# Ordering of repeated vector-engine writes in the mixer phase, the source of the initial sum-buffer credits, and the width of the head-statistic square root

A Trainium2 kernel in raw Bass, reviewed for correctness before it was run.

## The reference

~~~python
import jax, jax.numpy as jnp
from jax import lax
import numpy as np
D_MODEL = 2048
BATCH = 1
SEQ = 256
DEPTH = 1
HEAD_DIM = 128
RET_HEADS = (D_MODEL // 2) // HEAD_DIM
ATT_Q_HEADS = (D_MODEL // 2) // HEAD_DIM
ATT_KV_HEADS = ATT_Q_HEADS // 4
RET_WIDTH = RET_HEADS * HEAD_DIM
ATT_WIDTH = ATT_Q_HEADS * HEAD_DIM
KV_WIDTH = ATT_KV_HEADS * HEAD_DIM
MIX_WIDTH = RET_WIDTH + ATT_WIDTH
IN_WIDTH = 4 * RET_WIDTH + ATT_WIDTH + 2 * KV_WIDTH
D_FF = 256 * ((8 * D_MODEL // 3 + 255) // 256)
CHUNK = 128
WINDOW = 128
ROPE_THETA = 500000.0
ROPE_DIM = HEAD_DIM // 4
RET_THETA = 10000.0
EPS = 1e-6
kernel_name = "hybrid_retention_swa_sink_macaron"
def rms_norm(x, g):
    xf = x.astype(jnp.float32)
    y = xf * lax.rsqrt(jnp.mean(xf * xf, axis=-1, keepdims=True) + EPS)
    return (y * g.astype(jnp.float32)).astype(x.dtype)
def rope_tables(seq_len, dim, theta):
    inv = theta ** (-jnp.arange(0, dim, 2, dtype=jnp.float32) / dim)
    ang = jnp.arange(seq_len, dtype=jnp.float32)[:, None] * inv[None, :]
    ang = jnp.concatenate([ang, ang], axis=-1)
    return jnp.cos(ang), jnp.sin(ang)
def apply_rotary(x, cos, sin):
    c = cos[None, :, None, :].astype(x.dtype)
    s = sin[None, :, None, :].astype(x.dtype)
    x1, x2 = jnp.split(x, 2, axis=-1)
    return x * c + jnp.concatenate([-x2, x1], axis=-1) * s
def swiglu(h, w_gate, w_up, w_down):
    return (jax.nn.silu(h @ w_gate) * (h @ w_up)) @ w_down
def retention(q, k, v):
    B, S, H, d = q.shape
    dv = v.shape[-1]
    nc = S // CHUNK
    q = q.astype(jnp.float32)
    k = k.astype(jnp.float32) * (d ** -0.5)
    v = v.astype(jnp.float32)
    log_g = jnp.log1p(-jnp.exp2(-5.0 - jnp.arange(H, dtype=jnp.float32)))
    pos = jnp.arange(CHUNK, dtype=jnp.float32)
    diff = pos[:, None] - pos[None, :]
    intra_decay = jnp.where(diff[None] >= 0,
                            jnp.exp(jnp.maximum(diff, 0.0)[None] * log_g[:, None, None]), 0.0)
    qc = q.reshape(B, nc, CHUNK, H, d)
    kc = k.reshape(B, nc, CHUNK, H, d)
    vc = v.reshape(B, nc, CHUNK, H, dv)
    scores = jnp.einsum('bcnhd,bcmhd->bchnm', qc, kc) * intra_decay
    intra = jnp.einsum('bchnm,bcmhe->bcnhe', scores, vc)
    k_tail = jnp.exp((CHUNK - 1.0 - pos)[:, None] * log_g[None, :])
    chunk_kv = jnp.einsum('bcmhd,bcmhe->bchde', kc * k_tail[:, :, None], vc)
    chunk_decay = jnp.exp(CHUNK * log_g)[None, :, None, None]
    def step(state, kv):
        return state * chunk_decay + kv, state
    _, prev = lax.scan(step, jnp.zeros((B, H, d, dv), jnp.float32), jnp.moveaxis(chunk_kv, 1, 0))
    prev = jnp.moveaxis(prev, 0, 1)
    q_head = jnp.exp((pos + 1.0)[:, None] * log_g[None, :])
    cross = jnp.einsum('bcnhd,bchde->bcnhe', qc * q_head[:, :, None], prev)
    return (intra + cross).reshape(B, S, H, dv)
def sliding_window_sink_attention(q, k, v, sinks):
    B, S, Hq, d = q.shape
    Hkv = k.shape[2]
    G = Hq // Hkv
    nb = S // WINDOW
    qb = q.reshape(B, nb, WINDOW, Hkv, G, d)
    kb = k.reshape(B, nb, WINDOW, Hkv, d)
    vb = v.reshape(B, nb, WINDOW, Hkv, d)
    shift = lambda t: jnp.concatenate([jnp.zeros_like(t[:, :1]), t[:, :-1]], axis=1)
    kk = jnp.concatenate([shift(kb), kb], axis=2)
    vv = jnp.concatenate([shift(vb), vb], axis=2)
    s = jnp.einsum('bnqhgd,bnkhd->bnhgqk', qb, kk).astype(jnp.float32) * (d ** -0.5)
    blk = jnp.arange(nb)[:, None, None]
    qi = jnp.arange(WINDOW)[None, :, None]
    kj = jnp.arange(2 * WINDOW)[None, None, :]
    rel = WINDOW + qi - kj
    kpos = (blk - 1) * WINDOW + kj
    mask = (rel >= 0) & (rel < WINDOW) & (kpos >= 0)
    s = jnp.where(mask[None, :, None, None], s, jnp.finfo(jnp.float32).min)
    sink_col = jnp.broadcast_to(sinks.astype(jnp.float32).reshape(1, 1, Hkv, G, 1, 1),
                                s.shape[:-1] + (1,))
    p = jax.nn.softmax(jnp.concatenate([s, sink_col], axis=-1), axis=-1)[..., :-1]
    o = jnp.einsum('bnhgqk,bnkhd->bnqhgd', p.astype(v.dtype), vv)
    return o.reshape(B, S, Hq * d)
def setup_inputs(seed: int = 0) -> dict:
    key = jax.random.key(seed)
    ks = jax.random.split(key, 16)
    f32 = jnp.float32
    nrm = lambda k, shape, scale: jax.random.normal(k, shape, f32) * scale
    gain = lambda k, shape: 1.0 + 0.02 * jax.random.normal(k, shape, f32)
    return {
        "x": jax.random.normal(ks[0], (BATCH, SEQ, D_MODEL), f32),
        "ffn1_norm": gain(ks[1], (DEPTH, D_MODEL)),
        "ffn1_w_gate": nrm(ks[2], (DEPTH, D_MODEL, D_FF), D_MODEL ** -0.5),
        "ffn1_w_up": nrm(ks[3], (DEPTH, D_MODEL, D_FF), D_MODEL ** -0.5),
        "ffn1_w_down": nrm(ks[4], (DEPTH, D_FF, D_MODEL), D_FF ** -0.5),
        "mix_norm": gain(ks[5], (DEPTH, D_MODEL)),
        "w_in": nrm(ks[6], (DEPTH, D_MODEL, IN_WIDTH), D_MODEL ** -0.5),
        "q_norm": gain(ks[7], (DEPTH, HEAD_DIM)),
        "k_norm": gain(ks[8], (DEPTH, HEAD_DIM)),
        "attn_sinks": nrm(ks[9], (DEPTH, ATT_Q_HEADS), 1.0),
        "w_out": nrm(ks[10], (DEPTH, MIX_WIDTH, D_MODEL), MIX_WIDTH ** -0.5),
        "ffn2_norm": gain(ks[11], (DEPTH, D_MODEL)),
        "ffn2_w_gate": nrm(ks[12], (DEPTH, D_MODEL, D_FF), D_MODEL ** -0.5),
        "ffn2_w_up": nrm(ks[13], (DEPTH, D_MODEL, D_FF), D_MODEL ** -0.5),
        "ffn2_w_down": nrm(ks[14], (DEPTH, D_FF, D_MODEL), D_FF ** -0.5),
    }
def reference(x, ffn1_norm, ffn1_w_gate, ffn1_w_up, ffn1_w_down, mix_norm, w_in, q_norm, k_norm,
              attn_sinks, w_out, ffn2_norm, ffn2_w_gate, ffn2_w_up, ffn2_w_down):
    B, S, _ = x.shape
    cos_a, sin_a = rope_tables(S, ROPE_DIM, ROPE_THETA)
    cos_r, sin_r = rope_tables(S, HEAD_DIM, RET_THETA)
    split_at = [RET_WIDTH, 2 * RET_WIDTH, 3 * RET_WIDTH, 4 * RET_WIDTH,
                4 * RET_WIDTH + ATT_WIDTH, 4 * RET_WIDTH + ATT_WIDTH + KV_WIDTH]
    for l in range(DEPTH):
        h = rms_norm(x, ffn1_norm[l])
        x = x + 0.5 * swiglu(h, ffn1_w_gate[l], ffn1_w_up[l], ffn1_w_down[l])
        h = rms_norm(x, mix_norm[l])
        z = h @ w_in[l]
        q_r, k_r, v_r, g_r, q_a, k_a, v_a = jnp.split(z, split_at, axis=-1)
        q_r = apply_rotary(q_r.reshape(B, S, RET_HEADS, HEAD_DIM), cos_r, sin_r)
        k_r = apply_rotary(k_r.reshape(B, S, RET_HEADS, HEAD_DIM), cos_r, sin_r)
        v_r = v_r.reshape(B, S, RET_HEADS, HEAD_DIM)
        y_r = retention(q_r, k_r, v_r)
        y_r = y_r * lax.rsqrt(jnp.mean(y_r * y_r, axis=-1, keepdims=True) + EPS)
        y_r = (jax.nn.silu(g_r.astype(jnp.float32)) * y_r.reshape(B, S, RET_WIDTH)).astype(x.dtype)
        q_a = rms_norm(q_a.reshape(B, S, ATT_Q_HEADS, HEAD_DIM), q_norm[l])
        k_a = rms_norm(k_a.reshape(B, S, ATT_KV_HEADS, HEAD_DIM), k_norm[l])
        q_a = jnp.concatenate([apply_rotary(q_a[..., :ROPE_DIM], cos_a, sin_a), q_a[..., ROPE_DIM:]], axis=-1)
        k_a = jnp.concatenate([apply_rotary(k_a[..., :ROPE_DIM], cos_a, sin_a), k_a[..., ROPE_DIM:]], axis=-1)
        v_a = v_a.reshape(B, S, ATT_KV_HEADS, HEAD_DIM)
        y_a = sliding_window_sink_attention(q_a, k_a, v_a, attn_sinks[l])
        x = x + jnp.concatenate([y_r, y_a.astype(x.dtype)], axis=-1) @ w_out[l]
        h = rms_norm(x, ffn2_norm[l])
        x = x + 0.5 * swiglu(h, ffn2_w_gate[l], ffn2_w_up[l], ffn2_w_down[l])
    return x
_drawn_inputs = setup_inputs
def setup_inputs(seed=0):
    import zlib
    import numpy as np
    out = dict(_drawn_inputs(seed))
    spreads = {}
    factors = {'ffn1_norm': 5.308,
     'mix_norm': 3.346,
     'q_norm': 8.0,
     'k_norm': 8.0,
     'attn_sinks': 95.372,
     'ffn2_norm': 7.962}
    for name, (base, spread) in spreads.items():
        noise = np.random.default_rng([zlib.crc32(name.encode()), seed]).standard_normal(out[name].shape)
        drawn = base * np.exp(spread * noise) if base else spread * noise
        out[name] = __import__('jax').numpy.asarray(drawn.astype(out[name].dtype))
    for name, factor in factors.items():
        out[name] = (out[name] * factor).astype(out[name].dtype)
    return out
~~~

## The kernel before

This version failed with a data race:

~~~text
RaceCondition: Single-core race (core 0)
WRITE(nst) without proper synchronization with prior op WRITE(nst) which is DVE instruction #1, but this WRITE is only synchronized with DVE instructions through #0.
Prior Instruction I-4327 : DVE Memset out=[dt.float32@nst_set:[[8, 128], [1, 1]]] mode=Const constant=0  update:S[sum_room]++1
Current Instruction I-4332 : DVE TensorReduce wait:S[squared]>=8 out=[dt.float32@nst_set:[[8, 128], [1, 2]]] in=[dt.float32@ssq_set:[[8, 128], [4, 2], [1, 4]]] op=AluOpType.add axis=AxisListType.X  update:S[chain]++1
~~~

Parts that the change does not touch are left out, as marked.

~~~python
from contextlib import ExitStack
import concourse.bass as bass
from concourse import mybir
F32 = mybir.dt.float32
F32R = mybir.dt.float32r
ACT = mybir.ActivationFunctionType
ALU = mybir.AluOpType
AX_X = mybir.AxisListType.X
P = 128
EPS = 1e-6
NEG = -1e30
D_MODEL = 2048
SEQ = 256
D_FF = 5632
HD = 128
ROPE = 32
NTOK = SEQ // P
UW = 512
KT = UW // P
KG = D_MODEL // UW
NG = D_MODEL // UW
CH = D_FF // UW
HEADS = UW // HD
RAW = 4
SPLIT = 3
LEAD = SPLIT - 1
MIX = [("in", "kv", 5120), ("in", "qa0", 4096), ("in", "qa1", 4608),
# ... lines 28 to 30 left out
CHUNK_OF = {name: s for s, (_, name, _) in enumerate(MIX)}
OUTS = [name for kind, name, _ in MIX if kind == "out"]
FFN_UNITS = CH * (2 * KG + NG)
MIX_UNITS = 4 * len(MIX)
FIRST = {"ffn1": 0, "mix": FFN_UNITS, "ffn2": FFN_UNITS + MIX_UNITS}
UNITS = 2 * FFN_UNITS + MIX_UNITS
WORK = ["T ka", "T qa0", "S1 a0", "S0 a0", "PT1 a0", "PT0 a0", "PV a0", "T qa1", "S1 a1", "S0 a1",
        "T qr0", "PT1 a1", "PT0 a1", "PV a1", "T kr0", "R1 r0", "R0 r0", "Y r0", "TY r0",
        "T qr1", "T kr1", "R1 r1", "R0 r1", "Y r1", "TY r1"]
ROWS = ["ka", "qa0", "P1 a0", "P0 a0", "qa1", "qr0", "P1 a1", "P0 a1", "kr0", "y r0", "qr1", "kr1", "y r1"]
STATS = ["ka", "qa0", "qa1", "y r0", "y r1"]
Z_VECTOR = ["kv", "qa0", "qa1", "qr0", "kr0", "qr1", "kr1"]
Z_SCALAR = ["vr0", "gr0", "vr1", "gr1"]
AFTER = {3: ["ka"], 5: ["T ka"], 7: ["qa0"], 9: ["T qa0"], 10: ["S1 a0"], 11: ["S0 a0"],
         13: ["PT1 a0", "qa1"], 14: ["PT0 a0"], 15: ["PV a0", "qr0"], 16: ["T qa1"], 17: ["S1 a1"],
         18: ["S0 a1"], 19: ["T qr0", "kr0"], 20: ["PT1 a1"], 21: ["PT0 a1"], 22: ["PV a1"],
         23: ["T kr0", "vr0"], 24: ["R1 r0"], 25: ["R0 r0"], 26: ["Y r0"], 31: ["gr0"], 33: ["TY r0"],
         35: ["qr1"], 37: ["T qr1"], 39: ["kr1"], 41: ["T kr1"], 42: ["R1 r1"], 43: ["R0 r1"],
         47: ["vr1"], 48: ["Y r1"], 51: ["gr1"], 53: ["TY r1"]}
C_ID, C_COS, C_SIN, C_COSA, C_SINA, C_MASK = 0, 128, 384, 640, 704, 768
C_ALL = 1024
def build(nc, x, gains, ffn, w_in, w_out, q_norm, k_norm, sinks, consts, decay, out):
    with ExitStack() as ctx:
        def sb(name, shape, dt=F32):
            return ctx.enter_context(nc.sbuf_tensor(name, shape, dt))
        def sem(name):
            return ctx.enter_context(nc.semaphore(name))
        raw = sb("raw", [P, RAW, KT, UW])
        w_hi = sb("w_hi", [P, SPLIT, KT, UW], F32R)
        w_lo = sb("w_lo", [P, SPLIT, KT, UW], F32R)
        xs = sb("xs", [P, NTOK, D_MODEL])
        hT_hi = sb("hT_hi", [P, KG, KT * SEQ], F32R)
        hT_lo = sb("hT_lo", [P, KG, KT * SEQ], F32R)
        aT_hi = sb("aT_hi", [P, 2, KT * SEQ], F32R)
        aT_lo = sb("aT_lo", [P, 2, KT * SEQ], F32R)
        gate_s = sb("gate_s", [P, NTOK * UW])
        act_s = sb("act_s", [P, NTOK * UW])
        table = sb("table", [P, D_MODEL])
        rows = sb("rows", [P, 2, NTOK * UW])
        square = sb("square", [P, NTOK * UW])
        kaT = sb("kaT", [P, 2, SEQ])
        qT = sb("qT", [P, HEADS, SEQ])
        krT = sb("krT", [P, HEADS, SEQ])
        s1 = sb("s1", [P, HEADS, SEQ])
        s0 = sb("s0", [P, HEADS, P])
        t1 = sb("t1", [P, 2 * HEADS, P])
        t0 = sb("t0", [P, HEADS, P])
        va = sb("va", [P, NTOK, 2 * HD])
        vr = sb("vr", [P, NTOK, UW])
        const = sb("const", [P, C_ALL])
        qgain = sb("qgain", [P, HD])
        kgain = sb("kgain", [P, HD])
        sink = sb("sink", [P, 2 * HEADS])
        ssq = sb("ssq", [P, NTOK, NG])
        nst = sb("nst", [P, 4 * NTOK])
        hst = sb("hst", [P, 4, 2 * HEADS])
        sst = sb("sst", [P, 8, HEADS])
        banks = ctx.enter_context(nc.psum_tensor("banks", [P, 8, UW], F32))
        x_landed = [sem(f"x_landed{n}") for n in range(NG)]
        table_landed = sem("table_landed")
        const_landed = sem("const_landed")
        raw_landed = [sem(f"raw_landed{s}") for s in range(RAW)]
        hi_done = sem("hi_done")
        lo_done = sem("lo_done")
        unit_done = sem("unit_done")
        squared = sem("squared")
        mean_ready = sem("mean_ready")
        root_ready = sem("root_ready")
        normed = sem("normed")
        hT_raw = sem("hT_raw")
        hT_hi_done = sem("hT_hi_done")
        hT_lo_done = sem("hT_lo_done")
        silu_done = sem("silu_done")
        act_ready = sem("act_ready")
        aT_raw = sem("aT_raw")
        aT_hi_done = sem("aT_hi_done")
        aT_lo_done = sem("aT_lo_done")
        mT_hi_done = sem("mT_hi_done")
        half_done = sem("half_done")
        sum_room = sem("sum_room")
        z_free_v = sem("z_free_v")
        z_free_s = sem("z_free_s")
        work_ready = sem("work_ready")
        work_free = sem("work_free")
        rows_ready = sem("rows_ready")
        head_sq = sem("head_sq")
        head_mean = sem("head_mean")
        head_root = sem("head_root")
        score_max = sem("score_max")
        exp_done = sem("exp_done")
        v_copied = sem("v_copied")
        chain = sem("chain")
        stored = sem("stored")
        ident = const[:, C_ID:C_ID + P]
        cos_r = const[:, C_COS:C_COS + NTOK * HD].rearrange("p (t d) -> p t d", t=NTOK)
        sin_r = const[:, C_SIN:C_SIN + NTOK * HD].rearrange("p (t d) -> p t d", t=NTOK)
        cos_a = const[:, C_COSA:C_COSA + NTOK * ROPE].rearrange("p (t d) -> p t d", t=NTOK)
        sin_a = const[:, C_SINA:C_SINA + NTOK * ROPE].rearrange("p (t d) -> p t d", t=NTOK)
        mask = const[:, C_MASK:C_MASK + SEQ]
        decays = table[:, :].rearrange("p (h n) -> p h n", n=SEQ)
        pair = [banks[:, 0:2, :], banks[:, 2:4, :]]
        sums = banks[:, 4:8, :]
        work = banks[:, 6:8, :].rearrange("p b n -> p (b n)")
        flat = lambda a: a.rearrange("p b n -> p (b n)")
# ... lines 135 to 144 left out
        def up_to(names, name):
            return names.index(name) + 1
        block = ctx.enter_context(nc.Block())
        @block.sync
        def _(sp):
# ... lines 150 to 195 left out
            for g in range(NG):
                sp.wait_ge(sum_room, 4 + sums_before("ffn2") + 2 * NG * (CH - 1) + 2 * (g + 1))
                sp.dma_start(out_d[:, :, g * UW:(g + 1) * UW], xs[:, :, g * UW:(g + 1) * UW]).then_inc(stored, 16)
            sp.wait_ge(stored, 16 * NG)
        @block.tensor
        def _(pe):
# ... lines 202 to 220 left out
            def rows_sum(u, slot, which, first_sum, to):
                pe.wait_ge(lo_done, u + 1)
                left = aT_hi[:, which, :], aT_lo[:, which, :]
                pe.wait_ge(sum_room, first_sum + 1)
                product(slot, left, 0, to[0], True, True).then_inc(half_done, 1)
                pe.wait_ge(sum_room, first_sum + 2)
                product(slot, left, 1, to[1], True, True).then_inc(unit_done, 1)
            def norm_transposes(n, g):
# ... lines 229 to 276 left out
            def use(name):
                if WORK.index(name):
                    pe.wait_ge(work_free, WORK.index(name))
            def head_transposes(name, of_buffer, n):
                use("T " + name)
                pe.wait_ge(rows_ready, up_to(ROWS, name))
                at = lambda i: work[:, i * P:(i + 1) * P]
                of = lambda i: rows[:, of_buffer, ((i % 2) * n + i // 2) * P:((i % 2) * n + i // 2 + 1) * P]
# ... lines 285 to 330 left out
            def side(what):
                kind, _, name = what.partition(" ")
                if kind == "T":
                    head_transposes(name, {"qr0": 1, "kr1": 1}.get(name, 0), 2 if name == "ka" else HEADS)
                elif kind == "TY":
                    use(what)
                    pe.wait_ge(rows_ready, up_to(ROWS, "y " + name))
                    buf = {"r0": 1, "r1": 0}[name]
                    transpose(lambda i: work[:, i * P:(i + 1) * P],
# ... lines 340 to 345 left out
                elif kind == "PT1":
                    use(what)
                    pe.wait_ge(rows_ready, up_to(ROWS, "P1 " + name))
                    transpose(lambda i: work[:, i * P:(i + 1) * P],
                              lambda i: s1[:, i // 2, (i % 2) * P:(i % 2 + 1) * P], 2 * HEADS).then_inc(work_ready, 1)
                elif kind == "PT0":
                    use(what)
                    pe.wait_ge(rows_ready, up_to(ROWS, "P0 " + name))
                    transpose(lambda i: work[:, i * P:(i + 1) * P], lambda i: s0[:, i, :],
                              HEADS).then_inc(work_ready, 1)
# ... lines 356 to 363 left out
            def pair_free(s):
# ... lines 365 to 367 left out
                if kind == "out":
                    pe.wait_ge(sum_room, 4 + sums_before("mix") + 2 * NG * OUTS.index(name) + 6)
                elif name in Z_VECTOR:
                    pe.wait_ge(z_free_v, up_to(Z_VECTOR, name))
                else:
                    pe.wait_ge(z_free_s, up_to(Z_SCALAR, name))
            def multiply_mixer():
                u0 = FIRST["mix"]
                pe.wait_ge(silu_done, CH)
                for s, (kind, name, _) in enumerate(MIX):
# ... lines 378 to 383 left out
                    for g in range(4):
# ... lines 385 to 392 left out
                        else:
                            two = pair[s % 2] if g % 2 == 0 else sums[:, 0:2, :]
                            rows_sum(u, u % SPLIT, {"a0": 0, "a1": 1, "r0": 0, "r1": 1}[name],
                                     sums_before("mix") + 2 * NG * OUTS.index(name) + 2 * g,
                                     [two[:, 0, :], two[:, 1, :]])
                        for what in AFTER.get(t, ()):
# ... lines 399 to 403 left out
        def _(act):
# ... lines 405 to 419 left out
                    act.activation(square[:, 0:UW], xs[:, t, g * UW:(g + 1) * UW], ACT.Square,
                                   accum_out=ssq[:, t, g:g + 1]).then_inc(squared, 1)
            def square_final_x(phase, s):
                act.wait_ge(sum_room, 4 + sums_before(phase) + s + 2)
                square_x(1 if phase == "ffn1" else 2, s // 2 % NG)
            def norm(n, early):
                act.wait_ge(mean_ready, n + 1)
                act.activation(nst[:, 4:6], nst[:, 2:4], ACT.Sqrt).then_inc(root_ready, 1)
                for g in range(KG):
                    if g < len(early):
                        split(early[g])
                    act.wait_ge(hT_raw, n * KG + g + 1)
                    act.activation(hT_hi[:, g, :], flat(sums[:, 2 * (g % 2):2 * (g % 2) + 2, :]),
                                   ACT.Copy).then_inc(hT_hi_done, 1)
            def split_activation(phase, c, which=0):
                act.wait_ge(aT_raw, base(phase) + c + 1)
                act.activation(aT_hi[:, which, :], flat(pair[1]), ACT.Copy).then_inc(aT_hi_done, 1)
            def silu(phase, c, u):
                act.wait_ge(unit_done, u + 1)
                if phase == "ffn2" or not isinstance(c, int):
                    act.wait_ge(act_ready, base(phase) + c)
                act.activation(gate_s[:, :], flat(pair[0]), ACT.Silu).then_inc(silu_done, 1)
            def ffn_side(phase):
                u0 = FIRST[phase]
                for i in range(2 * KG):
                    split(u0 + i + LEAD)
                    if i == KG - 1:
                        silu(phase, 0, u0 + i)
                with act.Fori(1, CH) as c:
                    u = u0 + 2 * KG + (c - 1) * 12
                    for j in range(12):
                        i = 2 * KG + j + LEAD
                        split_hi(u + j + LEAD, i % SPLIT, i % RAW, (c - 1) * (12 // RAW) + (u0 + i) // RAW + 1)
                        if j == 1:
                            split_activation(phase, c - 1)
                        if j == KG - 1:
                            silu(phase, c, u + j)
                split_activation(phase, CH - 1)
                for g in range(NG):
                    split(u0 + FFN_UNITS - NG + g + LEAD)
                    if phase == "ffn1":
                        square_final_x(phase, 2 * NG * (CH - 1) + 2 * g)
            def z_done(name):
                act.wait_ge(unit_done, FIRST["mix"] + 4 * CHUNK_OF[name] + 4)
            def wait_work(name):
                act.wait_ge(work_ready, up_to(WORK, name))
            def root(name):
                act.wait_ge(head_mean, up_to(STATS, name))
                act.activation(hst[:, 2, :], hst[:, 1, :], ACT.Sqrt).then_inc(head_root, 1)
            def exps(k, a, s, width):
                act.wait_ge(score_max, k)
                for h in range(HEADS):
                    act.activation(s[:, h, :], s[:, h, :], ACT.Exp, bias=sst[:, 2, h:h + 1],
                                   accum_out=sst[:, 4, h:h + 1])
                act.activation(sst[:, 5, :], sst[:, 3, :], ACT.Exp).then_inc(exp_done, 1)
            def copy_work(name, to, n):
                wait_work(name)
                act.activation(to, work[:, 0:n], ACT.Copy).then_inc(work_free, 1)
            def side(what):
                kind, _, name = what.partition(" ")
                if what == "ka":
                    z_done("kv")
                    z = pair[CHUNK_OF["kv"] % 2]
                    act.activation(va[:, :, :], z[:, :, 2 * HD:4 * HD], ACT.Copy).then_inc(v_copied, 1)
                    act.activation(square[:, 0:4 * HD].rearrange("p (t n) -> p t n", t=NTOK),
                                   z[:, :, 0:2 * HD], ACT.Square).then_inc(head_sq, 1)
                    root("ka")
                elif what in ("qa0", "qa1"):
                    z_done(what)
                    act.activation(square[:, :], flat(pair[CHUNK_OF[what] % 2]), ACT.Square).then_inc(head_sq, 1)
                    root(what)
                elif kind == "T":
                    to = {"ka": kaT, "kr0": krT, "kr1": krT}.get(name, qT)
                    copy_work(what, to[:, :, :].rearrange("p h n -> p (h n)"), 2 * SEQ if name == "ka" else HEADS * SEQ)
                elif kind == "S1":
                    exps(2 * int(name[1]) + 1, int(name[1]), s1, SEQ)
                elif kind == "S0":
                    exps(2 * int(name[1]) + 2, int(name[1]), s0, P)
                elif kind == "PT1":
                    copy_work(what, t1[:, :, :].rearrange("p h n -> p (h n)"), 2 * HEADS * P)
                elif kind == "PT0":
                    copy_work(what, t0[:, :, :].rearrange("p h n -> p (h n)"), HEADS * P)
                elif kind in ("PV", "TY"):
                    wait_work(what)
                    act.activation(aT_hi[:, int(name[1]), :], work, ACT.Copy).then_inc(mT_hi_done, 1)
                elif what in ("vr0", "vr1"):
                    z_done(what)
                    if what == "vr1":
                        wait_work("Y r0")
                    act.activation(vr[:, :, :], pair[CHUNK_OF[what] % 2], ACT.Copy).then_inc(z_free_s, 1)
                elif kind == "Y":
                    wait_work(what)
                    act.activation(square[:, :], work, ACT.Square).then_inc(head_sq, 1)
                    root("y " + name)
                elif what in ("gr0", "gr1"):
                    z_done(what)
                    if what == "gr0":
                        act.wait_ge(act_ready, CH)
                    else:
                        act.wait_ge(rows_ready, up_to(ROWS, "y r0"))
                    act.activation(gate_s[:, :], flat(pair[CHUNK_OF[what] % 2]), ACT.Silu).then_inc(z_free_s, 1)
            def mixer_side():
                for t in range(MIX_UNITS):
                    split(FIRST["mix"] + t + LEAD)
                    for what in AFTER.get(t, ()):
                        side(what)
                    if t // 4 == CHUNK_OF["r1"]:
                        square_final_x("mix", 2 * NG * (len(OUTS) - 1) + 2 * (t % 4))
            for g in range(NG):
                act.wait_ge(x_landed[g], 16)
                square_x(0, g)
            norm(0, range(LEAD))
            ffn_side("ffn1")
# ... lines 533 to 537 left out
        def _(dve):
# ... lines 539 to 551 left out
            def norm(n, early):
                dve.wait_ge(squared, NTOK * NG * (n + 1))
                mark(dve.tensor_reduce(nst[:, 0:2], ssq[:, :, :], AX_X, ALU.add))
                settle()
                dve.tensor_scalar(nst[:, 2:4], nst[:, 0:2], 1.0 / D_MODEL, EPS, ALU.mult, ALU.add).then_inc(mean_ready, 1)
                dve.wait_ge(root_ready, n + 1)
                mark(dve.reciprocal(nst[:, 6:8], nst[:, 4:6]))
                settle()
                dve.wait_ge(table_landed, [16, 32, 64][n])
# ... lines 561 to 564 left out
                for g in range(KG):
                    if g >= 2:
                        dve.wait_ge(hT_raw, n * KG + g - 1)
                    for t in range(NTOK):
                        dve.scalar_tensor_tensor(out=rows[:, g % 2, t * UW:(t + 1) * UW],
                                                 in0=xs[:, t, g * UW:(g + 1) * UW], scalar=nst[:, 6 + t:7 + t],
                                                 in1=table[:, g * UW:(g + 1) * UW], op0=ALU.mult,
                                                 op1=ALU.mult).then_inc(normed, 1)
# ... lines 573 to 577 left out
            def add_sums(phase, u, g, s, to, scale):
                for t in range(NTOK):
                    if t == 0:
                        dve.wait_ge(half_done, (sums_before(phase) + s) // 2 + 1)
                    else:
                        dve.wait_ge(unit_done, u + 1)
                    part = xs[:, t, g * UW:(g + 1) * UW]
                    dve.scalar_tensor_tensor(out=part, in0=to[t], scalar=scale, in1=part, op0=ALU.mult,
                                             op1=ALU.add).then_inc(sum_room, 1)
            def split_activation(phase, c, which=0):
                dve.wait_ge(aT_hi_done, base(phase) + c + 1)
                dve.tensor_tensor(aT_lo[:, which, :], flat(pair[1]), aT_hi[:, which, :].bitcast(F32),
                                  ALU.subtract).then_inc(aT_lo_done, 1)
            def multiply_up(phase, c, u):
                dve.wait_ge(unit_done, u + 1)
                dve.wait_ge(silu_done, base(phase) + c + 1)
                dve.tensor_tensor(act_s[:, :], flat(pair[1]), gate_s[:, :], ALU.mult).then_inc(act_ready, 1)
            def ffn_side(phase):
                u0 = FIRST[phase]
                for i in range(2 * KG):
                    split(u0 + i + LEAD)
                    if i == 2 * KG - 1:
                        multiply_up(phase, 0, u0 + i)
                with dve.Fori(1, CH) as c:
                    u = u0 + 2 * KG + (c - 1) * 12
                    for j in range(12):
                        i = 2 * KG + j + LEAD
                        split_lo(u + j + LEAD, i % SPLIT, i % RAW)
                        if j == 1:
                            split_activation(phase, c - 1)
                        if j == 2 * KG - 1:
                            multiply_up(phase, c, u + j)
                        if j >= 2 * KG:
                            g = j - 2 * KG
                            dve.wait_ge(half_done, sums_before(phase) // 2 + NG * (c - 1) + g + 1)
                            for t in range(NTOK):
                                if t == 1:
                                    dve.wait_ge(unit_done, u + j + 1)
                                part = xs[:, t, g * UW:(g + 1) * UW]
                                dve.scalar_tensor_tensor(out=part, in0=sums[:, (2 * g + t) % 4, :], scalar=0.5,
                                                         in1=part, op0=ALU.mult, op1=ALU.add).then_inc(sum_room, 1)
                split_activation(phase, CH - 1)
                for g in range(NG):
                    u = u0 + FFN_UNITS - NG + g
                    split(u + LEAD)
                    add_sums(phase, u, g, 2 * NG * (CH - 1) + 2 * g,
                             [sums[:, (2 * g) % 4, :], sums[:, (2 * g + 1) % 4, :]], 0.5)
            def wait_work(name):
                dve.wait_ge(work_ready, up_to(WORK, name))
            def head_stats(name, n):
                dve.wait_ge(head_sq, up_to(STATS, name))
                mark(dve.tensor_reduce(hst[:, 0, 0:n], square[:, 0:n * HD].rearrange("p (h d) -> p h d", d=HD),
                                       AX_X, ALU.add))
                settle()
                dve.tensor_scalar(hst[:, 1, 0:n], hst[:, 0, 0:n], 1.0 / HD, EPS, ALU.mult,
                                  ALU.add).then_inc(head_mean, 1)
                dve.wait_ge(head_root, up_to(STATS, name))
                mark(dve.reciprocal(hst[:, 3, 0:n], hst[:, 2, 0:n]))
                settle()
            def each(a, n, d):
                return a.unsqueeze(2).to_broadcast([P, n, d])
            def norm_heads(name, heads, gain, buf, last_use):
                n = NTOK * heads
                z = pair[CHUNK_OF["kv" if name == "ka" else name] % 2][:, :, 0:heads * HD]
                out_rows = rows[:, buf, 0:n * HD]
                if last_use:
                    wait_work(last_use)
                head_stats(name, n)
                r4 = out_rows.rearrange("p (t h d) -> p t h d", t=NTOK, h=heads)
                dve.tensor_tensor(r4, z.rearrange("p t (h d) -> p t h d", d=HD),
                                  hst[:, 3, 0:n].rearrange("p (t h) -> p t h", t=NTOK).unsqueeze(3)
                                  .to_broadcast([P, NTOK, heads, HD]), ALU.mult).then_inc(z_free_v, 1)
                dve.wait_ge(z_free_v, up_to(Z_VECTOR, "kv" if name == "ka" else name))
                rf = out_rows.rearrange("p (h d) -> p h d", d=HD)
                mark(dve.tensor_tensor(rf, rf, gain[:, :].unsqueeze(1).to_broadcast([P, n, HD]), ALU.mult))
                settle()
                half = ROPE // 2
                turned = act_s[:, 0:n * ROPE].rearrange("p (t h d) -> p t h d", t=NTOK, h=heads)
                over = lambda a, w: a.unsqueeze(2).to_broadcast([P, NTOK, heads, w])
                mark(dve.tensor_tensor(turned[:, :, :, 0:half], r4[:, :, :, half:ROPE],
                                       over(sin_a[:, :, 0:half], half), ALU.mult))
                mark(dve.tensor_tensor(turned[:, :, :, half:ROPE], r4[:, :, :, 0:half],
                                       over(sin_a[:, :, half:ROPE], half), ALU.mult))
                settle()
                mark(dve.tensor_tensor(r4[:, :, :, 0:ROPE], r4[:, :, :, 0:ROPE], over(cos_a, ROPE), ALU.mult))
                settle()
                dve.tensor_tensor(r4[:, :, :, 0:ROPE], r4[:, :, :, 0:ROPE], turned, ALU.add).then_inc(rows_ready, 1)
            def rotate_heads(name, buf, last_use):
                z = pair[CHUNK_OF[name] % 2].rearrange("p t (h d) -> p t h d", d=HD)
                dve.wait_ge(unit_done, FIRST["mix"] + 4 * CHUNK_OF[name] + 4)
                if last_use:
                    wait_work(last_use)
                half = HD // 2
                r4 = rows[:, buf, :].rearrange("p (t h d) -> p t h d", t=NTOK, h=HEADS)
                turned = act_s[:, :].rearrange("p (t h d) -> p t h d", t=NTOK, h=HEADS)
                over = lambda a, w: a.unsqueeze(2).to_broadcast([P, NTOK, HEADS, w])
                mark(dve.tensor_tensor(r4, z, over(cos_r, HD), ALU.mult))
                mark(dve.tensor_tensor(turned[:, :, :, 0:half], z[:, :, :, half:HD],
                                       over(sin_r[:, :, 0:half], half), ALU.mult))
                dve.tensor_tensor(turned[:, :, :, half:HD], z[:, :, :, 0:half],
                                  over(sin_r[:, :, half:HD], half), ALU.mult).then_inc(z_free_v, 1)
                settle()
                dve.wait_ge(z_free_v, up_to(Z_VECTOR, name))
                dve.tensor_tensor(r4, r4, turned, ALU.add).then_inc(rows_ready, 1)
            def softmax(what, k, a, s, width, masked):
                wait_work(what)
                dve.scalar_tensor_tensor(out=s[:, :, :], in0=work[:, 0:HEADS * width].rearrange("p (h n) -> p h n", n=width),
                                         scalar=float(HD) ** -0.5,
                                         in1=masked.unsqueeze(1).to_broadcast([P, HEADS, width]),
                                         op0=ALU.mult, op1=ALU.add).then_inc(work_free, 1)
                dve.wait_ge(work_free, up_to(WORK, what))
                mark(dve.tensor_reduce(sst[:, 0, :], s[:, :, :], AX_X, ALU.max))
                settle()
                sinks4 = sink[:, a * HEADS:(a + 1) * HEADS]
                mark(dve.tensor_tensor(sst[:, 1, :], sst[:, 0, :], sinks4, ALU.max))
                settle()
                mark(dve.tensor_scalar(sst[:, 2, :], sst[:, 1, :], -1.0, None, ALU.mult))
                dve.tensor_tensor(sst[:, 3, :], sinks4, sst[:, 1, :], ALU.subtract).then_inc(score_max, 1)
                dve.wait_ge(exp_done, k)
                mark(dve.tensor_tensor(sst[:, 6, :], sst[:, 4, :], sst[:, 5, :], ALU.add))
                settle()
                mark(dve.reciprocal(sst[:, 7, :], sst[:, 6, :]))
                settle()
                dve.tensor_tensor(s[:, :, :], s[:, :, :], each(sst[:, 7, :], HEADS, width),
                                  ALU.mult).then_inc(rows_ready, 1)
            def decayed(what, r, to, width):
                wait_work(what)
                dve.wait_ge(table_landed, 48)
                dve.tensor_tensor(to[:, :, :].rearrange("p a n -> p (a n)").rearrange("p (h n) -> p h n", h=HEADS),
                                  work[:, 0:HEADS * width].rearrange("p (h n) -> p h n", n=width),
                                  decays[:, r * HEADS:(r + 1) * HEADS, 0:width], ALU.mult).then_inc(work_free, 1)
            def side(what):
                kind, _, name = what.partition(" ")
                if what == "ka":
                    dve.wait_ge(const_landed, 64)
                    norm_heads("ka", 2, kgain, 0, None)
                elif what == "qa0":
                    norm_heads("qa0", HEADS, qgain, 0, "T ka")
                elif what == "qa1":
                    norm_heads("qa1", HEADS, qgain, 0, "T qa0")
                elif what == "qr0":
                    rotate_heads(what, 1, None)
                elif what == "kr0":
                    rotate_heads(what, 0, "T qa1")
                elif what == "qr1":
                    rotate_heads(what, 0, "T kr0")
                elif what == "kr1":
                    rotate_heads(what, 1, "TY r0")
                elif kind == "S1":
                    a = int(name[1])
                    softmax(what, 2 * a + 1, a, s1, SEQ, mask)
                elif kind == "S0":
                    a = int(name[1])
                    softmax(what, 2 * a + 2, a, s0, P, mask[:, P:SEQ])
                elif kind in ("PV", "TY"):
                    dve.wait_ge(mT_hi_done, up_to(OUTS, name))
                    dve.tensor_tensor(aT_lo[:, int(name[1]), :], work, aT_hi[:, int(name[1]), :].bitcast(F32),
                                      ALU.subtract).then_inc(work_free, 1)
                elif kind == "R1":
                    decayed(what, int(name[1]), t1, SEQ)
                elif kind == "R0":
                    decayed(what, int(name[1]), t0, P)
                elif kind == "Y":
                    buf, last_use = {"r0": (1, "T qr0"), "r1": (0, "T qr1")}[name]
                    wait_work(last_use)
                    head_stats("y " + name, NTOK * HEADS)
                    dve.tensor_tensor(rows[:, buf, :].rearrange("p (h d) -> p h d", d=HD),
                                      work.rearrange("p (h d) -> p h d", d=HD),
                                      each(hst[:, 3, :], NTOK * HEADS, HD), ALU.mult).then_inc(work_free, 1)
                elif what in ("gr0", "gr1"):
                    buf = {"gr0": 1, "gr1": 0}[what]
                    dve.wait_ge(z_free_s, up_to(Z_SCALAR, what))
                    dve.wait_ge(work_free, up_to(WORK, "Y " + what[1:]))
                    dve.tensor_tensor(rows[:, buf, :], rows[:, buf, :], gate_s[:, :], ALU.mult).then_inc(rows_ready, 1)
            def mixer_side():
                for t in range(MIX_UNITS):
                    split(FIRST["mix"] + t + LEAD)
                    s, g = divmod(t, 4)
                    kind, name, _ = MIX[s]
                    if kind == "out":
                        two = pair[s % 2] if g % 2 == 0 else sums[:, 0:2, :]
                        add_sums("mix", FIRST["mix"] + t, g, 2 * NG * OUTS.index(name) + 2 * g,
                                 [two[:, 0, :], two[:, 1, :]], 1.0)
                    for what in AFTER.get(t, ()):
                        side(what)
            for i in range(4):
                dve.memset(nst[:, i:i + 1], 0.0).then_inc(sum_room, 1)
            norm(0, range(LEAD))
            ffn_side("ffn1")
            norm(1, ())
            mixer_side()
            norm(2, ())
            ffn_side("ffn2")
def tables():
    import numpy as np
    f32 = np.float32
    def rotary(dim, theta):
        inv = f32(theta) ** (-np.arange(0, dim, 2, dtype=f32) / f32(dim))
        ang = np.arange(SEQ, dtype=f32)[:, None] * inv[None, :]
        cos, sin = np.cos(ang), np.sin(ang)
        both = np.concatenate([cos, cos], 1), np.concatenate([-sin, sin], 1)
        return [a.reshape(NTOK, P, dim).transpose(1, 0, 2).reshape(P, NTOK * dim) for a in both]
    i, j = np.arange(P)[:, None], np.arange(SEQ)[None, :]
    mask = np.where((j > i) & (j <= P + i), 0.0, NEG)
    const = np.concatenate([np.eye(P), *rotary(HD, 10000.0), *rotary(ROPE, 500000.0), mask], 1).astype(f32)
    gamma = 1.0 - 2.0 ** (-5.0 - np.arange(2 * HEADS))
    ago = j - i
    decay = np.where(ago >= 0, gamma[:, None, None] ** np.maximum(ago, 0), 0.0) * HD ** -0.5
    return const, np.ascontiguousarray(decay.transpose(1, 0, 2).reshape(P, -1).astype(f32))
_INS = ["x", "ffn1_norm", "mix_norm", "ffn2_norm", "ffn1_w_gate", "ffn1_w_up", "ffn1_w_down",
        "ffn2_w_gate", "ffn2_w_up", "ffn2_w_down", "w_in", "w_out", "q_norm", "k_norm", "attn_sinks"]
def kernel(**inputs):
    import numpy as np
    import concourse.bacc as bacc
    from concourse.bass_utils import run_bass_kernel_spmd
    const, decay = tables()
    arrays = {name: np.ascontiguousarray(inputs[name]) for name in _INS}
    arrays["consts"], arrays["decays"] = const, decay
    nc = bacc.Bacc("TRN2", target_bir_lowering=False, num_devices=1)
    d = {name: nc.dram_tensor(f"in_{name}", a.shape, mybir.dt.from_np(a.dtype), kind="ExternalInput").ap()
         for name, a in arrays.items()}
    out = nc.dram_tensor("out_x", (1, SEQ, D_MODEL), F32, kind="ExternalOutput").ap()
    build(nc, d["x"], [d["ffn1_norm"], d["mix_norm"], d["ffn2_norm"]],
          {f: (d[f + "_w_gate"], d[f + "_w_up"], d[f + "_w_down"]) for f in ("ffn1", "ffn2")},
          d["w_in"], d["w_out"], d["q_norm"], d["k_norm"], d["attn_sinks"], d["consts"], d["decays"], out)
    r = run_bass_kernel_spmd(nc, [{f"in_{name}": a for name, a in arrays.items()}], core_ids=[0])
    return r.results[0]["out_x"]
~~~

## The change

The four starting credits on `sum_room` now come from memsets of a private `spare` tensor, so they no longer write `nst` just before the first norm reduces into it. The mixer steps in `norm_heads`, `rotate_heads` and `softmax` now wait for the previous `rows_ready` increment, where there is one, so the vector engine is ordered with its own last use of `act_s`, `sst`, `rows` and the score buffers. The square root for the key heads covers only the four statistics that exist for them.

~~~diff
--- before.py
+++ after.py
@@ -84,8 +84,9 @@
         ssq = sb("ssq", [P, NTOK, NG])
         nst = sb("nst", [P, 4 * NTOK])
         hst = sb("hst", [P, 4, 2 * HEADS])
         sst = sb("sst", [P, 8, HEADS])
+        spare = sb("spare", [P, 4])
         banks = ctx.enter_context(nc.psum_tensor("banks", [P, 8, UW], F32))
         x_landed = [sem(f"x_landed{n}") for n in range(NG)]
         table_landed = sem("table_landed")
         const_landed = sem("const_landed")
@@ -462,11 +463,11 @@
             def z_done(name):
                 act.wait_ge(unit_done, FIRST["mix"] + 4 * CHUNK_OF[name] + 4)
             def wait_work(name):
                 act.wait_ge(work_ready, up_to(WORK, name))
-            def root(name):
+            def root(name, n=NTOK * HEADS):
                 act.wait_ge(head_mean, up_to(STATS, name))
-                act.activation(hst[:, 2, :], hst[:, 1, :], ACT.Sqrt).then_inc(head_root, 1)
+                act.activation(hst[:, 2, 0:n], hst[:, 1, 0:n], ACT.Sqrt).then_inc(head_root, 1)
             def exps(k, a, s, width):
                 act.wait_ge(score_max, k)
                 for h in range(HEADS):
                     act.activation(s[:, h, :], s[:, h, :], ACT.Exp, bias=sst[:, 2, h:h + 1],
@@ -482,9 +483,9 @@
                     z = pair[CHUNK_OF["kv"] % 2]
                     act.activation(va[:, :, :], z[:, :, 2 * HD:4 * HD], ACT.Copy).then_inc(v_copied, 1)
                     act.activation(square[:, 0:4 * HD].rearrange("p (t n) -> p t n", t=NTOK),
                                    z[:, :, 0:2 * HD], ACT.Square).then_inc(head_sq, 1)
-                    root("ka")
+                    root("ka", 4)
                 elif what in ("qa0", "qa1"):
                     z_done(what)
                     act.activation(square[:, :], flat(pair[CHUNK_OF[what] % 2]), ACT.Square).then_inc(head_sq, 1)
                     root(what)
@@ -623,8 +624,11 @@
                     add_sums(phase, u, g, 2 * NG * (CH - 1) + 2 * g,
                              [sums[:, (2 * g) % 4, :], sums[:, (2 * g + 1) % 4, :]], 0.5)
             def wait_work(name):
                 dve.wait_ge(work_ready, up_to(WORK, name))
+            def own_rows(name):
+                if ROWS.index(name):
+                    dve.wait_ge(rows_ready, ROWS.index(name))
             def head_stats(name, n):
                 dve.wait_ge(head_sq, up_to(STATS, name))
                 mark(dve.tensor_reduce(hst[:, 0, 0:n], square[:, 0:n * HD].rearrange("p (h d) -> p h d", d=HD),
                                        AX_X, ALU.add))
@@ -641,8 +645,9 @@
                 z = pair[CHUNK_OF["kv" if name == "ka" else name] % 2][:, :, 0:heads * HD]
                 out_rows = rows[:, buf, 0:n * HD]
                 if last_use:
                     wait_work(last_use)
+                own_rows(name)
                 head_stats(name, n)
                 r4 = out_rows.rearrange("p (t h d) -> p t h d", t=NTOK, h=heads)
                 dve.tensor_tensor(r4, z.rearrange("p t (h d) -> p t h d", d=HD),
                                   hst[:, 3, 0:n].rearrange("p (t h) -> p t h", t=NTOK).unsqueeze(3)
@@ -664,8 +669,9 @@
                 dve.tensor_tensor(r4[:, :, :, 0:ROPE], r4[:, :, :, 0:ROPE], turned, ALU.add).then_inc(rows_ready, 1)
             def rotate_heads(name, buf, last_use):
                 z = pair[CHUNK_OF[name] % 2].rearrange("p t (h d) -> p t h d", d=HD)
                 dve.wait_ge(unit_done, FIRST["mix"] + 4 * CHUNK_OF[name] + 4)
+                own_rows(name)
                 if last_use:
                     wait_work(last_use)
                 half = HD // 2
                 r4 = rows[:, buf, :].rearrange("p (t h d) -> p t h d", t=NTOK, h=HEADS)
@@ -680,8 +686,9 @@
                 dve.wait_ge(z_free_v, up_to(Z_VECTOR, name))
                 dve.tensor_tensor(r4, r4, turned, ALU.add).then_inc(rows_ready, 1)
             def softmax(what, k, a, s, width, masked):
                 wait_work(what)
+                own_rows(what.replace("S", "P"))
                 dve.scalar_tensor_tensor(out=s[:, :, :], in0=work[:, 0:HEADS * width].rearrange("p (h n) -> p h n", n=width),
                                          scalar=float(HD) ** -0.5,
                                          in1=masked.unsqueeze(1).to_broadcast([P, HEADS, width]),
                                          op0=ALU.mult, op1=ALU.add).then_inc(work_free, 1)
@@ -760,9 +767,9 @@
                                  [two[:, 0, :], two[:, 1, :]], 1.0)
                     for what in AFTER.get(t, ()):
                         side(what)
             for i in range(4):
-                dve.memset(nst[:, i:i + 1], 0.0).then_inc(sum_room, 1)
+                dve.memset(spare[:, i:i + 1], 0.0).then_inc(sum_room, 1)
             norm(0, range(LEAD))
             ffn_side("ffn1")
             norm(1, ())
             mixer_side()
~~~

## The check

The check is the build for the chip, then a run in the instruction-level simulator with its race detector on. The run must end, and the outputs must be finite and agree with the reference within bounds. The ways it can end:

A. it passes
B. a data race: two accesses to the same memory (SBUF, PSUM or DRAM) that nothing orders, a PSUM bank conflict among them
C. a semaphore race: a wait that different increments can meet, or an increment or clear that is not ordered with a wait and can change what the wait sees
D. deadlock or hang: instructions wait on each other for ever, whether the build finds the cycle, the simulator stops, or the run times out
E. NaN or inf turns up in an output or on the way
F. wrong values: finite, but they differ from the reference by more than the check allows
G. a read of memory that was never written or still holds another tile's data, or an access out of bounds
H. the build refuses the kernel: no space, an operand or instruction that the hardware rules do not allow, or a check of the builder such as low-precision accumulation
I. the chip stops the program with an error

## The review, before the run

**Reported race.** The memsets now write `spare[:, i:i+1]`, four disjoint columns that nothing reads. `nst[:, 0:2]` is first written by the `tensor_reduce`. All eight `nst` columns are written before they are read: 0:2, then 2:4, then 4:6 by ACT, then 6:8. The `sum_room` offset stays 4, so `rows_sum` and `square_final_x` keep their counts.

**Space.** The listed SBUF tensors add up to 210,272 bytes per partition, and `spare` adds 16. The usable size is about 212,992, so it fits.

**`own_rows` counts.** The DVE increments `rows_ready` in `AFTER` order: ka(3), qa0(7), P1 a0(10), P0 a0(11), qa1(13), qr0(15), P1 a1(17), P0 a1(18), kr0(19), gr0(31), qr1(35), kr1(39), gr1(51). This is exactly `ROWS`. Each new wait asks for increments the DVE has already issued, so it cannot hang. `what.replace("S", "P")` gives names that are in `ROWS`.

**`act_s` as `turned`.** qr0 passes no `last_use`, so before the change nothing ordered it after qa1's closing add. `own_rows("qr0")` waits for 5, which is that add.

**`sst`.** In S0, the reciprocal into column 7 follows S1's last multiply, which reads column 7. `own_rows` orders the two. Columns 0, 1 and 6 are ordered by `settle()`. Columns 2 to 5 are ordered by `score_max` and `exp_done`, with k running 1 to 4 on both engines.

**`hst`.** "ka" has n=4. `root("ka", 4)` reads only columns 0:4, which `head_stats` wrote. The other users fill all 8. Reuse is ordered by `head_mean`, `head_root`, and the `z_free_v` or `work_free` wait after the multiply.

**`rows`.** Buffer 0 carries ka, qa0, qa1, kr0, qr1, y r1. Buffer 1 carries qr0, y r0, kr1. Each `last_use` names the transpose that read the previous tenant. The two `None` cases follow norm(1), whose PE reads the DVE has met through the `hT` chain.

**`work` and `work_free`.** ACT and DVE both increment `work_free`. PE's `use` waits for the full index before writing the next item, so the 25 increments are strictly ordered. `AFTER` gives `WORK` order. For PV and TY, ACT reads first and the DVE waits `mT_hi_done`, so the two never read the bank together. For Y, `head_sq` does the same.

**Other buffers.**
- `qT`, `krT`, `t1`, `t0`: each rewrite waits on a `work_ready` later than the last PE reader.
- `gate_s`: gr0 waits `act_ready >= CH` (11 multiplies). gr1 waits for "y r0". The first silu of ffn2 is ordered by TY r1.
- `square`: every head square is followed by a `head_mean` wait before the next write.
- `aT` index 0 and 1: rewritten at t=33 and t=53. The `AFTER` slots leave room for out a0 and a1 before those steps; the part of `MIX` that fixes this is not shown.

**Sums.** `half_done` is 44 after ffn1 and 60 after the mixer, matching `sums_before // 2` with 88 and 120. PE's wait for `first_sum + 1` means sums through `first_sum - 4` are done. That covers both the bank reuse and the read-modify-write of `xs` eight sums earlier. The final store waits for 212 = 4+120+88.

**Deadlock.** ACT and DVE both issue `split(t + LEAD)` before the side work of t. Freeing the slot needs only unit t-1. Pair reuse two chunks later follows the release of its occupant in every slot that `AFTER` implies.

**Numerics.** Masked scores are near -1e30 and exponentiate to 0. The row maximum includes the sink, so the sum is at least about 1. The rotary signs and decay powers match the reference.

**Least trust.** The parts not shown: SP's table reloads, PE's waits for `ident`, `vr` and the last `aT_lo`, and `square_x`'s own ordering. The earlier run stopped near its start, so the mixer has no shown run. A same-engine or cross-engine race there is the likeliest failure.

A 0.60, B 0.18, C 0.03, D 0.06, E 0.02, F 0.06, G 0.03, H 0.01, I 0.01

Forecast: A

## The result

The version passed the check.

## Why

**The first norm.** The earlier run decides this part. The detector stopped at the `TensorReduce` into `nst`, which was waiting on `S[squared]>=8`. ACT raises that semaphore after squaring `xs`, and that chain never meets the memsets, so nothing ordered two DVE writes to the same columns.

The memsets now write `spare[:, i:i+1]`. No line shown reads `spare`, and its four columns are disjoint, so no order is needed.

Moving the memsets had to keep the four increments. The DVE gives 4 + 88 + 32 + 88 = 212, and SP's last store waits for 4 + 120 + 80 + 8 = 212. Deleting the memsets without changing the constants would leave 208, and PE's first `pe.wait_ge(sum_room, first_sum + 1)` would wait for an add that itself needs PE's `half_done`. That variant was not run.

**`act_s` between rotations.** `rotate_heads` writes `turned` without any `settle()` before it.
- For qr0 there is no `last_use`. The previous user of `act_s` is qa1's closing add, and the transpose "T qa1" comes later in `AFTER` (16 against 15). `dve.wait_ge(rows_ready, ROWS.index(name))` asks for 5, which is that add.
- For kr1, `last_use` is "TY r0" at 33, before qr1's add at 35. `own_rows` asks for 11, which is qr1's add. Here the order probably held already: before kr1 the DVE does the `split` for unit 41, whose slot needs unit 38 done (the review's "unit t-1"), and PE issues unit 38 after "T qr1" at 37, which waits for that add.

The count must be the index. `up_to(ROWS, "qr0")` is 6, an increment that only qr0's own last instruction gives, so the DVE would wait on itself for ever (not run). It also matters that `ROWS` lists the increments in `AFTER` order. The thirteen entries match: 3, 7, 10, 11, 13, 15, 17, 18, 19, 31, 35, 39, 51.

**`hst` for the key heads.** With 2 heads, n = 4, and `head_stats` writes `hst[:, 1, 0:n]`. "ka" is the first user of `hst`, so the old `hst[:, 1, :]` would have read four columns that no instruction had written. `root("ka", 4)` reads only what exists. The full-width callers have n = 8.

**Banks 6 and 7.** For PV, TY and Y, ACT reads `work` first. The DVE starts only after `mT_hi_done` or `head_sq`, and PE writes the next `WORK` item into the banks only after `pe.wait_ge(work_free, WORK.index(name))`. For PV and TY, dropping the DVE's `mT_hi_done` wait would let two engines touch one bank at once.

**Space.** The tensors listed come to 210,272 bytes per partition, plus 16 for `spare`. The build accepted it.

**Not settled.** The earlier run stopped in the first norm, so it says nothing of the mixer. No run removes one edit at a time, so the pass shows the set is sufficient, not that each part is needed. Several added waits look redundant. In `norm_heads` the `settle()` inside `head_stats` already follows the previous row's last DVE instruction. In `softmax` the `work_free` wait does the same for `sst`, and `wait_work` already follows PE's transposes of the previous scores, which met their `rows_ready`. This reading relies on the detector counting an engine's instructions as a prefix, as "only synchronized with DVE instructions through #0" suggests.

## On a chip

The pass does not show the accuracy of `ACT.Sqrt` and `ACT.Exp` on silicon, which the Trainium skill's "ScalarE: Activation LUTs" page measures at up to 58 and 165 ULP on [1,2), nor any timing. It rests on that page; no chip run is shown.

## The review in hindsight

The forecast was right. Two steps decided it. One was matching the thirteen `rows_ready` increments against `ROWS`, which ruled out a hang from the new waits. The other was finding that qr0 has no `last_use`, so that `own_rows("qr0")` is what orders its write of `act_s` after qa1's add. The 212 count also closed the risk that moving the memsets disturbed the credits.

One step credits the new wait with an order that probably held already. The review says of the reciprocal into `sst` column 7 that "`own_rows` orders the two". Between S1's last multiply and that reciprocal, `softmax` already has `dve.wait_ge(work_free, up_to(WORK, what))` and several `settle()` calls. Each waits on a later DVE instruction, so the statement is true but the new wait was probably not needed for it.

The review also stops at qr0 for `act_s`. kr1's `last_use`, "TY r0", precedes qr1's closing add too, but there the `split` for unit 41 already follows PE's "T qr1". Neither point changes the forecast.

## What to carry to other kernels

When a detector reports two unordered writes by one engine, look for every other place where that engine reuses a buffer with only another engine's semaphore in front; program order did not count as an order here. When dummy instructions exist only to give semaphore credits, point them at memory nobody else uses and recount the credits to the last wait. When a wait is placed on a counter the same engine raises, check that it asks only for increments issued earlier, and that the name list follows issue order.
